# A change to a kernel

A Trainium2 kernel in Tile. Each change is traced through the code before it is run; then its result is given, and at the end why.

## The inputs

From the reference program:

~~~python
D_MODEL = 2048
BATCH = 1
SEQ = 256
DEPTH = 2
DEC_BATCH = 1
DEC_SEQ = 32
PAST_LEN = 128
CHUNK = 64
H_R = 8
DK = D_MODEL // 16
DV = D_MODEL // 8
QKW = H_R * DK
RV = H_R * DV
D_MLP = D_MODEL
G_MLP = 8
DG = D_MLP // G_MLP
GMLP_CHUNK = 128
ROPE_BASE = 10000.0
EPS = 1e-6
IN_SIZES = (QKW, QKW, RV, RV, D_MLP, D_MLP, D_MLP, D_MODEL, D_MODEL)
N_IN = QKW * 2 + RV * 2 + D_MLP * 3 + D_MODEL * 2
kernel_name = "retention_gmlp_gated_stream_step"
_drawn_inputs = setup_inputs
def setup_inputs(seed: int = 0) -> dict:
    key = jax.random.key(seed)
    ks = jax.random.split(key, 14)
    f32 = jnp.float32
    nrm = lambda k, shape, scale: jax.random.normal(k, shape, f32) * scale
    return {
        "x_prompt": nrm(ks[0], (BATCH, SEQ, D_MODEL), 1.0),
        "x_sample": nrm(ks[1], (DEC_BATCH, DEC_SEQ, D_MODEL), 1.0),
        "state_ret": nrm(ks[2], (DEPTH, DEC_BATCH, H_R, DK, DV), 0.5),
        "norm_g": 1.0 + nrm(ks[3], (DEPTH, D_MODEL), 0.02),
        "w_in": nrm(ks[4], (DEPTH, D_MODEL, N_IN), D_MODEL ** -0.5),
        "ws": nrm(ks[5], (DEPTH, G_MLP, GMLP_CHUNK, GMLP_CHUNK), GMLP_CHUNK ** -0.5),
        "ws_b": 1.0 + nrm(ks[6], (DEPTH, G_MLP, GMLP_CHUNK), 0.1),
        "ln_g": 1.0 + nrm(ks[7], (DEPTH, D_MLP), 0.02),
        "ln_b": nrm(ks[8], (DEPTH, D_MLP), 0.01),
        "w_ret_out": nrm(ks[9], (DEPTH, RV, D_MODEL), RV ** -0.5),
        "w_mlp_out": nrm(ks[10], (DEPTH, D_MLP, D_MODEL), D_MLP ** -0.5),
        "w_o": nrm(ks[11], (DEPTH, D_MODEL, D_MODEL), D_MODEL ** -0.5),
        "final_g": 1.0 + nrm(ks[12], (D_MODEL,), 0.02),
    }
def setup_inputs(seed=0):
    import zlib
    import numpy as np
    out = dict(_drawn_inputs(seed))
    spreads = {}
    factors = {'ln_g': 7.794, 'ln_b': 15.597, 'final_g': 8.454}
    for name, (base, spread) in spreads.items():
        noise = np.random.default_rng([zlib.crc32(name.encode()), seed]).standard_normal(out[name].shape)
        drawn = base * np.exp(spread * noise) if base else spread * noise
        out[name] = __import__('jax').numpy.asarray(drawn.astype(out[name].dtype))
    for name, factor in factors.items():
        out[name] = (out[name] * factor).astype(out[name].dtype)
    return out
~~~

## The kernel

This version passes the check below.

~~~python
from contextlib import ExitStack
import numpy as np
import concourse.bass as bass
import concourse.tile as tile
from concourse import mybir
from concourse._compat import with_exitstack
F32 = mybir.dt.float32
F32R = mybir.dt.float32r
I32 = mybir.dt.int32
AF = mybir.ActivationFunctionType
ALU = mybir.AluOpType
P = 128
DM = 2048
DEPTH = 2
TP = 256
TS = 32
T = TP + TS
PAST = 128
NK = DM // P
NPR = DM // 256
H = 8
DK = 128
EPS = 1e-6
BLK = (0, 128, 160)
TOK = ((0, 128), (1, 128), (2, 32))
Q0, K0, V0, GR0, U0, VM0, GM0, AR0, AM0 = 0, 4, 8, 16, 24, 32, 40, 48, 56
W_RET, W_MLP, W_O = 64, 72, 80
NPAIRS = 88
KP = 4
NPC = NK // KP
LOOK = 3
WARM = 5
RAW = 4
@with_exitstack
def trunk(ctx: ExitStack, tc: tile.TileContext, a, o):
    nc = tc.nc
    V, S, PE = nc.vector, nc.scalar, nc.tensor
    sb = ctx.enter_context(tc.tile_pool(name="sb", bufs=1))
    psw = ctx.enter_context(tc.tile_pool(name="psw", bufs=2, space=bass.MemoryType.PSUM))
    psx = ctx.enter_context(tc.tile_pool(name="psx", bufs=4, space=bass.MemoryType.PSUM))
    dr = ctx.enter_context(tc.tile_pool(name="dr", bufs=1, space=bass.MemoryType.DRAM))
    ctx.enter_context(tc.manual_schedule())
    def st(shape, tag, dt=F32, bufs=1):
        return sb.tile(shape, dt, tag=tag, name=tag, bufs=bufs)
    def aux():
        return psx.tile([P, 512], F32, tag="aux", name="aux")
    xs = dr.tile([P, NK, T], F32, name="xs", tag="xs")
    ident = st([P, P], "ident")
    ones = st([P, 4], "ones")
    fgv = st([P, 3], "fgv")
    cos = st([P, T], "cos")
    sin = st([P, T], "sin")
    kdec = st([P, H, 3], "kdec")
    qdec = st([P, H, TS], "qdec")
    ng = st([P, DEPTH, NK], "ng")
    fg = st([P, NK], "fg")
    zero = st([P, P], "so")
    qdh = [st([P, P], f"qdh{i}", F32R) for i in range(2)]
    qdl = [st([P, P], f"qdl{i}", F32R) for i in range(2)]
    w2s = [st([P, P], f"w2s{i}", F32R) for i in range(2)]
    mvl = st([P, 3, 2], "mvl")
    rst = st([P, 3], "rstok")
    def load(dst, src):
        nc.sync.dma_start(out=dst, in_=src)
    def rsqrt(src, n, tag):
        v = st([P, n], tag + "v", bufs=2)
        V.tensor_scalar(out=v, in0=src, scalar1=EPS, scalar2=None, op0=ALU.add)
        return newton(v, n, tag)
    def newton(v, n, tag, wide=None):
        y = st([P, n], tag + "y", bufs=2)
        t = st([P, n], tag + "t", bufs=2)
        V.tensor_scalar(out=t.bitcast(I32), in0=v.bitcast(I32), scalar1=1, scalar2=None,
                        op0=ALU.logical_shift_right)
        V.tensor_scalar(out=y.bitcast(I32), in0=t.bitcast(I32), scalar1=-1, scalar2=0x5F3759DF,
                        op0=ALU.mult, op1=ALU.add)
        for i in range(3):
            V.scalar_tensor_tensor(out=t, in0=y, scalar=-0.5, in1=y, op0=ALU.mult, op1=ALU.mult)
            V.tensor_tensor(out=t, in0=t, in1=v, op=ALU.mult)
            if i == 2 and wide is not None:
                shape = [P, n, wide.shape[2]]
                V.scalar_tensor_tensor(out=wide, in0=t.unsqueeze(2).to_broadcast(shape), scalar=1.5,
                                       in1=y.unsqueeze(2).to_broadcast(shape), op0=ALU.add, op1=ALU.mult)
                return wide
            V.scalar_tensor_tensor(out=y, in0=t, scalar=1.5, in1=y, op0=ALU.add, op1=ALU.mult)
        return y
    def to_hi(src, hi):
        S.copy(out=hi, in_=src)
    def to_lo(src, hi, lo):
        V.tensor_tensor(out=lo, in0=src, in1=hi.bitcast(F32), op=ALU.subtract)
    def mm3(out, lh, ll, rh, rl, start=True, stop=True):
        PE.matmul(out, lh, rh, start=start, stop=False)
        PE.matmul(out, lh, rl, start=False, stop=False)
        PE.matmul(out, ll, rh, start=False, stop=stop)
    HALF = slice(64, 128)
    ODD = (slice(32, 64), slice(96, 128))
    def fourfold(x):
        z4 = st([P, 2, P], "z4")
        S.copy(out=z4.rearrange("p j (r t) -> p j r t", r=4),
               in_=x[:, :, TP:T].unsqueeze(2).to_broadcast([P, 2, 4, TS]))
        return z4
    class Set:
        def __init__(self, phys):
            self.phys = phys
            self.hi, self.lo = [None] * NPR, [None] * NPR
        def alloc(self, c):
            self.hi[c] = st([P, 2, T], f"{self.phys}h{c}", F32R)
            self.lo[c] = st([P, 2, T], f"{self.phys}l{c}", F32R)
            return self.hi[c], self.lo[c]
    state = {}
    def prep_hi(hs, c, x, g):
        hi, lo = hs.alloc(c)
        for jj in range(2):
            kt = 2 * c + jj
            S.activation(out=hi[:, jj], in_=x[:, jj], func=AF.Copy, scale=g[:, kt:kt + 1])
    def prep_lo(hs, c, x, g):
        hi, lo = hs.hi[c], hs.lo[c]
        for jj in range(2):
            kt = 2 * c + jj
            V.scalar_tensor_tensor(out=lo[:, jj], in0=x[:, jj], scalar=g[:, kt:kt + 1],
                                   in1=hi[:, jj].bitcast(F32), op0=ALU.mult, op1=ALU.subtract)
    def add_sq(c, x):
        if c == 0:
            state["acc2"] = st([P, 2, T], "acc2")
            S.activation(out=state["acc2"], in_=x, func=AF.Square)
            yield
        else:
            sq = st([P, 2, T], "z", bufs=3)
            S.activation(out=sq, in_=x, func=AF.Square)
            yield
            V.tensor_tensor(out=state["acc2"], in0=state["acc2"], in1=sq, op=ALU.add)
    def rs_gen(last=None):
        acc = state["acc2"][:, 0]
        parts = [acc]
        if last is None:
            V.tensor_tensor(out=acc, in0=acc, in1=state["acc2"][:, 1], op=ALU.add)
            x4 = st([P, P], "wsr", bufs=2)
            V.tensor_copy(out=x4.rearrange("p (r t) -> p r t", r=4),
                          in_=acc[:, TP:T].unsqueeze(1).to_broadcast([P, 4, TS]))
            yield
            yield
        else:
            parts.append(last)
        p = aux()
        PE.matmul(p[:, 0:3], ident, ones[:, 1:4], start=True, stop=False)
        for n, x in enumerate(parts):
            for b in range(3):
                t = x4 if b == 2 and last is None else x[:, BLK[b]:BLK[b] + P]
                PE.matmul(p[:, b:b + 1], t, ones[:, 0:1],
                          start=False, stop=(n == len(parts) - 1 and b == 2))
        v = st([P, 3], "rsv")
        V.tensor_scalar(out=v, in0=p[:, 0:3], scalar1=1.0 / DM, scalar2=EPS, op0=ALU.mult, op1=ALU.add)
        if last is not None:
            y, t = st([P, 3], "rsy", bufs=2), st([P, 3], "rst", bufs=2)
            S.activation(out=t, in_=v, func=AF.Sqrt)
            V.reciprocal(out=y, in_=t)
            V.scalar_tensor_tensor(out=t, in0=y, scalar=-0.5, in1=y, op0=ALU.mult, op1=ALU.mult)
            V.tensor_tensor(out=t, in0=t, in1=v, op=ALU.mult)
            V.scalar_tensor_tensor(out=y, in0=t, scalar=1.5, in1=y, op0=ALU.add, op1=ALU.mult)
            dg = st([P, 3, P], "z", bufs=3)
            p = aux()
            for b, n in ((0, P), (1, P), (2, TS)):
                V.tensor_scalar(out=dg[:, b, 0:n], in0=ident[:, P - n:P], scalar1=y[:, b:b + 1], scalar2=None,
                                op0=ALU.mult)
                PE.matmul(p[:, b * P:b * P + n], state["ones"], dg[:, b, 0:n], start=True, stop=True)
            state["rs"] = p[:, 0:T]
            return
        yb = newton(v, 3, "rs", st([P, 3, P], "z", bufs=3))
        yield
        yield
        p = aux()
        PE.matmul(p[:, 0:128], yb[:, 0], ident, start=True, stop=True)
        PE.matmul(p[:, 128:256], yb[:, 1], ident, start=True, stop=True)
        PE.matmul(p[:, 256:288], yb[:, 2], ident[:, 96:128], start=True, stop=True)
        rs = st([P, T], "rsb")
        S.copy(out=rs, in_=p[:, 0:T])
        S.copy(out=rst, in_=yb[:, :, 0])
        yield
        state["rs"] = rs
        cr, sr = st([P, T], "cosr"), st([P, T], "sinr")
        V.tensor_tensor(out=cr, in0=cos, in1=rs, op=ALU.mult)
        V.tensor_tensor(out=sr, in0=sin, in1=rs, op=ALU.mult)
        state["cr"], state["sr"] = cr, sr
    def bc2(x):
        return x.unsqueeze(1).to_broadcast([P, 2, T])
    def scaled(ps, tag="z", bufs=3):
        z = st([P, 2, T], tag, bufs=bufs)
        V.tensor_tensor(out=z, in0=ps[:, :, 0:T], in1=bc2(state["rs"]), op=ALU.mult)
        return z
    def put_tokens(zt, src):
        V.transpose(out=zt[:, :, 0:8], in_=src[:, :, 0:TP].rearrange("p j (b t) -> p j b t", t=TS))
        V.transpose(out=zt[:, :, 8:12], in_=src[:, :, TP:T].unsqueeze(2).to_broadcast([P, 2, 4, TS]))
    def write_blocks(zt):
        zd = dr.tile([24, 32, 4, 32], F32, name="zd", tag="zd", bufs=3)
        for q in range(4):
            load(zd[:, :, q].rearrange("x t c -> t x c"), zt[32 * q:32 * q + 32])
        return zd
    def read_blocks(zd, dst):
        load(dst, zd.rearrange("(y b) t a c -> (b t) y (a c)", b=4))
    def write_tokens(zt):
        return write_blocks(zt.rearrange("p j b c -> p (j b) c"))
    def read_tokens(zd, dst):
        read_blocks(zd, dst.rearrange("p j b c -> p (j b) c"))
    def halves2(p):
        return p.rearrange("p (j c) -> p j c", j=2)
    def evac_vm(l, c, ps):
        if state.get("vml") != l:
            state["vml"] = l
            state["bst"] = st([P, 3, NPR, 6], "bst")
        bst = state["bst"]
        zt = st([P, 2, 12, TS], "zt")
        put_tokens(zt, ps)
        zd = write_tokens(zt)
        yield
        yield
        if c == 0:
            state["vmt"] = st([P, NPR, 2, 3, P], "vmacc")
        vmt = state["vmt"]
        read_tokens(zd, vmt[:, c])
        yield
        yield
        yield
        while "rs" not in state:
            yield
        for b in range(3):
            S.activation(out=vmt[:, c, :, b], in_=vmt[:, c, :, b], func=AF.Gelu, scale=rst[:, b:b + 1])
        yield
        for b in range(3):
            V.bn_stats(out=bst[:, b, c], in_=vmt[:, c, :, b])
        if c == NPR - 1:
            for b in range(3):
                V.bn_aggr(out=mvl[:, b], in_=bst[:, b].rearrange("p a s -> p (a s)"))
            state["ln"] = rsqrt(mvl[:, :, 1], 3, "ln")
    def load_sgu(l, g):
        if g == NPR:
            return
        lg, lb = st([P, 416], "c0", bufs=2)[:, 0:256], st([P, 256], "c1", bufs=2)
        load(lg, a["ln_g"][l, g].partition_broadcast(P))
        load(lb, a["ln_b"][l, g].partition_broadcast(P))
        bs = st([P, 384], "wh", bufs=2)[:, 0:T]
        load(bs, a["ws_b"][l, g].partition_broadcast(P))
        wr = st([P, P], "wsr", bufs=2)
        load(wr, a["ws"][l, g])
        wq = st([P, TS], "wsq", bufs=2)
        load(wq, a["ws_s"][l, g])
        state["sgu", g] = (lg, lb, bs, wr, wq)
    def sgu_gen(l, g):
        lg, lb, bs, wr, wq = state.pop(("sgu", g))
        while "ln" not in state:
            yield
        if g == 0:
            yield
        vmt, r = state["vmt"], state["ln"]
        if g == NPR - 1:
            state.pop("ln")
        V.memset(wr[64:128, 0:64], 0.0)
        w2 = st([P, 2, P], "wsp", F32R)
        to_hi(wr, w2[:, 0])
        wsk = st([P, TS], "wsk", F32R, bufs=2)
        to_hi(wq, wsk)
        for b in range(3):
            x = vmt[:, g, :, b]
            V.scalar_tensor_tensor(out=x, in0=x, scalar=mvl[:, b, 0:1], in1=halves2(lg),
                                   op0=ALU.subtract, op1=ALU.mult)
            V.scalar_tensor_tensor(out=x, in0=x, scalar=r[:, b:b + 1], in1=halves2(lb),
                                   op0=ALU.mult, op1=ALU.add)
            if b == 0:
                yield
                to_lo(wr, w2[:, 0], w2[:, 1])
                for q in ODD:
                    to_lo(wq[q], wsk[q], wsk[q])
        yield
        vh, vl = st([P, 2, 3, P], "vh", F32R, bufs=2), st([P, 2, 2, P], "vl", F32R, bufs=2)
        to_hi(vmt[:, g], vh)
        load(halves2(o["gv"][l, :, g * 256:g * 256 + 256]), vmt[0:TS, g, :, 2])
        load_sgu(l, g + 1)
        yield
        to_lo(vmt[:, g, :, 0:2], vh[:, :, 0:2], vl)
        to_lo(vmt[HALF, g, :, 2], vh[HALF, :, 2], vh[HALF, :, 2])
        yield
        while ("u", g) not in state:
            yield
        sg = st([P, 2, T], "rqh")
        ps_ = aux()
        for d in range(2):
            p = aux().rearrange("p (b h i) -> p b h i", b=2, h=2)
            for b in range(2):
                PE.matmul(p[:, b], vh[:, d, b], w2, start=True, stop=False)
                PE.matmul(p[:, b, 0], vl[:, d, b], w2[:, 0], start=False, stop=True)
            PE.matmul(ps_[:, d * TS:d * TS + TS], vh[:, d, 2], wsk, start=True, stop=True)
            x = sg[:, d, 0:TP].rearrange("p (b i) -> p b i", b=2)
            V.tensor_tensor(out=x, in0=p[:, :, 1], in1=bs[:, 0:TP].rearrange("p (b i) -> p b i", b=2), op=ALU.add)
            V.tensor_tensor(out=x, in0=p[:, :, 0], in1=x, op=ALU.add)
        V.tensor_tensor(out=sg[:, :, TP:T], in0=ps_[:, 0:2 * TS].rearrange("p (d i) -> p d i", d=2),
                        in1=bs[:, TP:T].unsqueeze(1).to_broadcast([P, 2, TS]), op=ALU.add)
        V.tensor_tensor(out=sg, in0=sg, in1=state.pop(("u", g)), op=ALU.mult)
        state["s", g] = sg
    def pre_vm(l, c):
        if c == 5:
            load_sgu(l, 0)
    def start_sgu(l, g):
        if g:
            start(sgu_gen(l, g - 1))
    def evac_u(l, g, ps):
        z = scaled(ps, "zu", 2)
        S.activation(out=z, in_=z, func=AF.Gelu)
        yield
        state["u", g] = z
    def evac_gm(l, g, ps):
        z = scaled(ps)
        S.activation(out=z, in_=z, func=AF.Silu)
        yield
        while ("s", g) not in state:
            yield
        V.tensor_tensor(out=z, in0=z, in1=state.pop(("s", g)), op=ALU.mult)
        hi, lo = state["mg"].alloc(g)
        to_hi(z, hi)
        yield
        to_lo(z, hi, lo)
    def evac_am(l, c, ps):
        z = scaled(ps)
        S.activation(out=z, in_=z, func=AF.Sigmoid)
        state["sig", c] = z
        return
        yield
    SIG = (("rqh", 1), ("rql", 1), ("rkh", 1), ("rkl", 1), ("zu", 2), ("zu", 2), ("z", 3), ("z", 3))
    def evac_ar(l, c, ps):
        z = scaled(ps, *SIG[c])
        S.activation(out=z, in_=z, func=AF.Sigmoid)
        state["sig", c] = z
        return
        yield
    def evac_mlp(l, c, ps):
        if c == 0:
            t = st([P, 8 * 768], "vmacc")
            n = NPR * 2 * T
            state["acc"] = t[:, 0:n].rearrange("p (c j t) -> p c j t", c=NPR, j=2)
            state["rows"] = t[:, n:n + 1536].rearrange("p (n j b c) -> p n j b c", n=2, j=2, b=3)
        V.tensor_tensor(out=state["acc"][:, c], in0=ps[:, :, 0:T], in1=state.pop(("sig", c)), op=ALU.mult)
        return
        yield
    def rotary(ps, tag, key):
        cr, sr = state["cr"], state["sr"]
        r = st([P, 2, T], "zu", bufs=2)
        t = st([P, 2, T], "z", bufs=3)
        V.tensor_tensor(out=r, in0=ps[:, :, 0:T], in1=bc2(cr), op=ALU.mult)
        bh = [64, 2, T]
        V.tensor_tensor(out=t[0:64], in0=ps[64:128, :, 0:T],
                        in1=sr[64:128].unsqueeze(1).to_broadcast(bh), op=ALU.mult)
        yield
        V.tensor_tensor(out=t[64:128], in0=ps[0:64, :, 0:T],
                        in1=sr[0:64].unsqueeze(1).to_broadcast(bh), op=ALU.mult)
        V.tensor_tensor(out=r, in0=r, in1=t, op=ALU.add)
        hi, lo = st([P, 2, T], tag + "h", F32R), st([P, 2, T], tag + "l", F32R)
        to_hi(r, hi)
        yield
        to_lo(r, hi, lo)
        state[key] = r, hi, lo
    def pre_q(l, hp):
        for h in (2 * hp, 2 * hp + 1):
            d = st([P, 416], "c0", bufs=2)
            load(d, a["dmask"][h])
            state["d", h] = d
    def evac_q(l, hp, ps):
        yield from rotary(ps, "rq", "q")
    def evac_k(l, hp, ps):
        yield from rotary(ps, "rk", "k")
        r, rh, rl = state["k"]
        q, qh, ql = state["q"]
        r4 = fourfold(r)
        zt = st([P, 2, 12, TS], "zt")
        put_tokens(zt, r)
        zd = write_tokens(zt)
        yield
        kf = state["rows"][:, 0]
        for jj in range(2):
            h = 2 * hp + jj
            p, p2 = aux(), aux()
            j0, j1 = slice(0, 128), slice(128, 256)
            mm3(p[:, 0:256], rh[:, jj, j0], rl[:, jj, j0], qh[:, jj, 0:256], ql[:, jj, 0:256])
            mm3(p[:, 256:384], rh[:, jj, j1], rl[:, jj, j1], qh[:, jj, j1], ql[:, jj, j1])
            PE.matmul(p2[:, 0:TS], r4[:, jj], q[:, jj, TP:T], start=True, stop=True)
            d = state.pop(("d", h))
            w = st([P, 2 * T], "z", bufs=3)
            V.tensor_tensor(out=w[:, 0:384], in0=p[:, 0:384], in1=d[:, 0:384], op=ALU.mult)
            V.tensor_tensor(out=w[:, 384:416], in0=p2[:, 0:TS], in1=d[:, 384:416], op=ALU.mult)
            V.tensor_tensor(out=w[:, 416:448], in0=q[:, jj, TP:T], in1=qdec[:, h], op=ALU.mult)
            wh, wl = st([P, 384], "wh", F32R, bufs=2), st([P, 384], "wl", F32R, bufs=2)
            w2 = w2s[jj][:, 0:TS]
            parts = ((w[:, 0:384], wh, wl), (w[:, 416:448], qdh[jj][:, 0:TS], qdl[jj][:, 0:TS]),
                     (w[HALF, 384:416], w2[HALF], w2[HALF]))
            for src, hi, lo in parts[:2]:
                to_hi(src, hi)
            to_hi(w[:, 384:416], w2)
            yield
            for src, hi, lo in parts:
                to_lo(src, hi, lo)
            state["w", h] = (wh, wl)
            if jj == 0:
                read_tokens(zd, kf)
        yield
        yield
        kh, kl = st([P, 2, 3, P], "kdh", F32R), st([P, 2, 2, P], "kdl", F32R)
        for jj in range(2):
            for b in range(3):
                dc = kdec[:, 2 * hp + jj, b:b + 1]
                S.activation(out=kh[:, jj, b], in_=kf[:, jj, b], func=AF.Copy, scale=dc)
        for jj in range(2):
            for b in range(3):
                q = HALF if b == 2 else slice(0, P)
                V.scalar_tensor_tensor(out=kl[:, jj, b] if b < 2 else kh[q, jj, b], in0=kf[q, jj, b],
                                       scalar=kdec[q, 2 * hp + jj, b:b + 1],
                                       in1=kh[q, jj, b].bitcast(F32), op0=ALU.mult, op1=ALU.subtract)
        state["kd"] = (kh, kl)
    def evac_v(l, h, ps):
        jj = h % 2
        zt = st([P, 2, 12, TS], "zt")
        put_tokens(zt, ps)
        zd = write_tokens(zt)
        yield
        yield
        s0 = st([P, 256], "c1", bufs=2)
        load(s0, a["s0"][l, h])
        vf = state["rows"][:, 1 - jj]
        read_tokens(zd, vf)
        yield
        yield
        yield
        s0h, s0l = st([P, 256], "s0h", F32R), st([P, 256], "s0l", F32R)
        vh, vl = st([P, 2, 3, P], "vh", F32R, bufs=2), st([P, 2, 2, P], "vl", F32R, bufs=2)
        for b in range(3):
            S.activation(out=vh[:, :, b], in_=vf[:, :, b], func=AF.Copy, scale=rst[:, b:b + 1])
        to_hi(s0, s0h)
        yield
        to_lo(s0, s0h, s0l)
        for b in range(2):
            V.scalar_tensor_tensor(out=vl[:, :, b], in0=vf[:, :, b], scalar=rst[:, b:b + 1],
                                   in1=vh[:, :, b].bitcast(F32), op0=ALU.mult, op1=ALU.subtract)
        for q in ODD:
            V.scalar_tensor_tensor(out=vh[q, :, 2], in0=vf[q, :, 2], scalar=rst[q, 2:3],
                                   in1=vh[q, :, 2].bitcast(F32), op0=ALU.mult, op1=ALU.subtract)
        yield
        while ("w", h) not in state or "kd" not in state:
            yield
        wh, wl = state.pop(("w", h))
        kh, kl = state["kd"]
        if jj:
            state.pop("kd")
        po, pq = aux(), aux()
        v0, v1, u0, u1 = vh[:, :, 0], vh[:, :, 1], vl[:, :, 0], vl[:, :, 1]
        pa, pb, pc = halves2(po[:, 0:256]), halves2(po[:, 256:512]), pq[:, 0:256]
        mm3(pa, wh[:, 0:128], wl[:, 0:128], v0, u0)
        mm3(pb, wh[:, 128:256], wl[:, 128:256], v0, u0, stop=False)
        mm3(pb, wh[:, 256:384], wl[:, 256:384], v1, u1, start=False)
        PE.matmul(halves2(pc), w2s[jj], vh[:, :, 2], start=True, stop=False)
        mm3(pc, qdh[jj], qdl[jj], s0h, s0l, start=False)
        bst = st([P, 3, 6], "gst", bufs=2)
        mv = st([P, 3, 2], "mvg", bufs=2)
        src = (po[:, 0:256], po[:, 256:512], pq[:, 0:256])
        for b in range(3):
            V.bn_stats(out=bst[:, b], in_=src[b])
        for b in range(3):
            V.bn_aggr(out=mv[:, b], in_=bst[:, b])
        y = rsqrt(mv[:, :, 1], 3, "gn")
        nb = st([P, 3], "gnb", bufs=2)
        V.scalar_tensor_tensor(out=nb, in0=mv[:, :, 0], scalar=-1.0, in1=y, op0=ALU.mult, op1=ALU.mult)
        yield
        on = st([P, 3, 256], "on")
        for b in range(3):
            S.activation(out=on[:, b], in_=src[b], func=AF.Identity, bias=nb[:, b:b + 1], scale=y[:, b:b + 1])
        p = aux()
        mm3(halves2(p[:, 0:256]), kh[:, jj, 0], kl[:, jj, 0], v0, u0, stop=False)
        mm3(halves2(p[:, 0:256]), kh[:, jj, 1], kl[:, jj, 1], v1, u1, start=False)
        PE.matmul(halves2(p[:, 256:512]), kh[:, jj, 2], vh[:, :, 2], start=True, stop=True)
        so = st([P, 2, 256], "so")
        S.copy(out=so[:, 0], in_=p[:, 0:256])
        V.scalar_tensor_tensor(out=so[:, 1], in0=s0, scalar=float(GAMMA[h] ** TS), in1=p[:, 256:512],
                               op0=ALU.mult, op1=ALU.add)
        yield
        load(o["sp"][l, h], so[:, 0])
        load(o["ss"][l, h], so[:, 1])
        zt = st([P, 24, TS], "zt")
        V.transpose(out=zt, in_=on.rearrange("p b (f t) -> p (b f) t", t=TS))
        zd = write_blocks(zt)
        yield
        yield
        zr = state["rows"][:, 1 - jj].rearrange("p j b c -> p (j b) c")
        read_blocks(zd, zr)
        yield
        yield
        yield
        state["on", h] = zr.rearrange("p (b j) t -> p j b t", b=3)
    def evac_gr(l, h, ps):
        z = scaled(ps)
        S.activation(out=z, in_=z, func=AF.Silu)
        yield
        while ("on", h) not in state:
            yield
        on = state.pop(("on", h))
        x = z[:, :, 0:TP].rearrange("p j (b t) -> p j b t", b=2)
        V.tensor_tensor(out=x, in0=x, in1=on[:, :, 0:2], op=ALU.mult)
        V.tensor_tensor(out=z[:, :, TP:T], in0=z[:, :, TP:T], in1=on[:, :, 2, 0:TS], op=ALU.mult)
        hi, lo = state["rg"].alloc(h)
        to_hi(z, hi)
        yield
        to_lo(z, hi, lo)
    def evac_ret(l, c, ps):
        z = state.pop(("sig", c))
        V.tensor_tensor(out=z, in0=ps[:, :, 0:T], in1=z, op=ALU.mult)
        V.tensor_tensor(out=z, in0=z, in1=state["acc"][:, c], op=ALU.add)
        hi, lo = state["mr"].alloc(c)
        to_hi(z, hi)
        yield
        to_lo(z, hi, lo)
    def load_x(l, c):
        if c < NPR:
            x = st([P, 2, T], "zu", bufs=2)
            load(x, (a["x"] if l == 0 else xs)[:, 2 * c:2 * c + 2])
            state["x", c] = x
    def pre_o(l, c):
        if c == 0:
            load_x(l, 0)
            load_x(l, 1)
    def evac_o(l, c, ps):
        x = state.pop(("x", c))
        V.tensor_tensor(out=x, in0=ps[:, :, 0:T], in1=x, op=ALU.add)
        if l + 1 < DEPTH:
            hs = state["h"]
            prep_hi(hs, c, x, ng[:, l + 1])
            sq = add_sq(c, x)
            next(sq)
            yield
            prep_lo(hs, c, x, ng[:, l + 1])
            run(sq)
            load(xs[:, 2 * c:2 * c + 2], x)
            if c == NPR - 1:
                state.pop("rs")
                start(rs_gen())
        else:
            if c == 0:
                state["yg"] = st([P, NPR, 2, T], "vmacc")
                state["ones"] = st([P, P], "so")
                V.memset(state["ones"], 1.0)
                S.activation(out=fgv, in_=mvl[:, :, 0], func=AF.Square)
                S.activation(out=fgv, in_=fgv, func=AF.Sqrt)
            scale_out(c, x, 0)
            scale_out(c, x, 1)
            sq = add_sq(c, x)
            next(sq)
            yield
            run(sq)
        load_x(l, c + 2)
    def run(gen):
        for _ in gen:
            pass
    def scale_out(c, x, jj):
        kt = 2 * c + jj
        S.activation(out=state["yg"][:, c, jj], in_=x[:, jj], func=AF.Copy, scale=fg[:, kt:kt + 1])
    def evac_last(jj, c, p):
        x, acc2 = state["x", c], state["acc2"]
        V.tensor_tensor(out=x[:, jj], in0=p, in1=x[:, jj], op=ALU.add)
        sq = st([P, 2, T], "z", bufs=3)[:, 0]
        V.tensor_tensor(out=sq, in0=x[:, jj], in1=x[:, jj], op=ALU.mult)
        if jj == 0:
            V.tensor_tensor(out=acc2[:, 0], in0=acc2[:, 0], in1=acc2[:, 1], op=ALU.add)
            V.tensor_tensor(out=acc2[:, 0], in0=acc2[:, 0], in1=sq, op=ALU.add)
        scale_out(c, x, jj)
        return sq
    jobs = []
    sets = {}
    for l in range(DEPTH):
        A, B = ("A", "B") if l % 2 == 0 else ("B", "A")
        hs, mg, rg, mr = Set(A), Set(B), Set(B), Set(A)
        sets[l] = (hs, mg, rg, mr)
        def job(pair, ops, fn, c, pre=None, l=l):
            jobs.append((l, pair, ops, fn, c, pre))
        for c in range(NPR):
            job(VM0 + c, hs, evac_vm, c, pre_vm)
        for g in range(NPR):
            job(U0 + g, hs, evac_u, g, start_sgu)
            if g:
                job(GM0 + g - 1, hs, evac_gm, g - 1)
        job(GM0 + NPR - 1, hs, evac_gm, NPR - 1, lambda l, g: start_sgu(l, NPR))
        job(AM0, hs, evac_am, 0)
        for c in range(NPR):
            if c + 1 < NPR:
                job(AM0 + c + 1, hs, evac_am, c + 1)
            job(W_MLP + c, mg, evac_mlp, c)
        for hp in range(H // 2):
            job(Q0 + hp, hs, evac_q, hp, pre_q)
            job(K0 + hp, hs, evac_k, hp)
            for jj in range(2):
                job(V0 + 2 * hp + jj, hs, evac_v, 2 * hp + jj)
            for jj in range(2):
                job(GR0 + 2 * hp + jj, hs, evac_gr, 2 * hp + jj)
        for c in range(NPR):
            job(AR0 + c, hs, evac_ar, c)
        for c in range(NPR):
            job(W_RET + c, rg, evac_ret, c)
        for c in range(NPR):
            job(W_O + c, mr, evac_o, c, pre_o)
    pieces = [(j, i) for j in range(2, len(jobs)) for i in range(NPC)]
    pieces = [(0, 0), (1, 0), (0, 1), (0, 2), (1, 1), (0, 3), (1, 2), (1, 3)] + pieces
    raws, halves = {}, {}
    def emit_raw(s):
        if s >= len(pieces):
            return
        j, i = pieces[s]
        l, pair = jobs[j][0], jobs[j][1]
        r = st([P, KP, 256], "raw", bufs=RAW)
        load(r, wsrc(l, pair)[:, i * KP:i * KP + KP])
        raws[s] = r
    def wsrc(l, pair):
        if pair < 64:
            return a["w_in"][l, pair]
        return a[("w_ret", "w_mlp", "w_o")[(pair - 64) // 8]][l, (pair - 64) % 8]
    def emit_hi(s):
        if s >= len(pieces):
            return
        h = st([P, KP, 256], "whi", F32R, bufs=LOOK + 2)
        to_hi(raws[s], h)
        halves[s] = (h, None)
    def emit_lo(s):
        if s >= len(pieces):
            return
        r, h = raws.pop(s), halves[s][0]
        lo = st([P, KP, 256], "wlo", F32R, bufs=LOOK + 1)
        to_lo(r, h, lo)
        halves[s] = (h, lo)
    active = []
    def start(gen):
        active.append(gen)
    def tick():
        for g in list(active):
            try:
                next(g)
            except StopIteration:
                active.remove(g)
    x0 = st([P, NPR, 2, T], "vmacc")
    hs0 = sets[0][0]
    def load0(c):
        load(x0[:, c], a["x"][:, 2 * c:2 * c + 2])
    def prep0(c):
        prep_hi(hs0, c, x0[:, c], ng[:, 0])
        prep_lo(hs0, c, x0[:, c], ng[:, 0])
    r0 = st([P, KP, 256], "raw", bufs=RAW)
    def load_r0(eng, k, n):
        eng.dma_start(out=r0[:, k:k + n], in_=wsrc(0, VM0)[:, k:k + n])
    S.dma_start(out=ng, in_=a["norm_g"])
    load_r0(S, 0, 1)
    load(x0[:, 0, 0], a["x"][:, 0])
    load(x0[:, 0, 1], a["x"][:, 1])
    load_r0(nc.sync, 1, 1)
    V.memset(zero, 0.0)
    V.memset(ones, 0.0)
    V.memset(ones[:, 0:1], 1.0)
    V.memset(mvl, 1.0)
    S.copy(out=fg[:, 0:1], in_=ones[:, 0:1])
    warm = aux()
    for _ in range(WARM):
        PE.matmul(warm[:, 0:P], zero, zero, start=True, stop=True)
    load_r0(nc.sync, 2, 2)
    load0(1)
    emit_raw(1)
    load0(2)
    load0(3)
    emit_raw(2)
    load0(4)
    load0(5)
    emit_raw(3)
    h0 = st([P, KP, 256], "whi", F32R, bufs=LOOK + 2)
    l0 = st([P, KP, 256], "wlo", F32R, bufs=LOOK + 1)
    for k in range(KP):
        c, jj = k // 2, k % 2
        if jj == 0:
            hs0.alloc(c)
        xh, xl, x, g = hs0.hi[c][:, jj], hs0.lo[c][:, jj], x0[:, c, jj], ng[:, 0, k:k + 1]
        S.activation(out=xh, in_=x, func=AF.Copy, scale=g)
        to_hi(r0[:, k], h0[:, k])
        V.scalar_tensor_tensor(out=xl, in0=x, scalar=g, in1=xh.bitcast(F32), op0=ALU.mult, op1=ALU.subtract)
        to_lo(r0[:, k], h0[:, k], l0[:, k])
    halves[0] = h0, l0
    emit_hi(1)
    emit_lo(1)
    prep0(2)
    prep0(3)
    emit_hi(2)
    emit_lo(2)
    prep0(4)
    prep0(5)
    emit_raw(4)
    load0(6)
    load0(7)
    emit_raw(5)
    for n, t in (("ident", ident), ("cos", cos), ("sin", sin), ("kdec", kdec), ("qdec", qdec),
                 ("final_g", fg)):
        load(t, a[n])
    emit_hi(3)
    emit_raw(6)
    tiles = {}
    last = len(jobs) - 1
    for s, (j, i) in enumerate(pieces):
        l, pair, ops, fn, c, pre = jobs[j]
        emit_hi(s + LOOK + 1)
        emit_lo(s + LOOK)
        emit_raw(s + LOOK + RAW)
        if s == 1:
            prep0(6)
            prep0(7)
        if i == 0:
            if j == last:
                tiles[j] = [aux(), aux()]
            else:
                ps = psw.tile([P, 2, 512], F32, tag="ps", name="ps")
                tiles[j] = [ps[:, 0], ps[:, 1], ps]
            hs, mg, rg, mr = sets[l]
            state["mg"], state["rg"], state["mr"] = mg, rg, mr
            if l + 1 < DEPTH:
                state["h"] = sets[l + 1][0]
            if pre is not None:
                pre(l, c)
        po = tiles[j]
        h, lo = halves.pop(s)
        def mm(k, jj):
            kt = i * KP + k
            xh, xl = ops.hi[kt // 2][:, kt % 2], ops.lo[kt // 2][:, kt % 2]
            cs = slice(jj * 128, jj * 128 + 128)
            mm3(po[jj][:, 0:T], h[:, k, cs], lo[:, k, cs], xh, xl,
                start=(kt == 0), stop=(kt == NK - 1))
        def mm_by_term(k):
            xh, xl = ops.hi[k // 2][:, k % 2], ops.lo[k // 2][:, k % 2]
            for w, x, first in ((h, xh, k == 0), (h, xl, False), (lo, xh, False)):
                for jj in range(2):
                    PE.matmul(po[jj][:, 0:T], w[:, k, jj * 128:jj * 128 + 128], x, start=first, stop=False)
        if j == last and i == NPC - 1:
            for jj in range(2):
                for k in range(KP):
                    mm(k, jj)
                last_sq = evac_last(jj, c, po[jj][:, 0:T])
        elif s == 0:
            for k in range(KP):
                mm_by_term(k)
        else:
            for k in range(KP):
                for jj in range(2):
                    mm(k, jj)
            if i == NPC - 1:
                start(fn(l, c, po[2]))
        tick()
        if 1 <= s < 5:
            for cc in (2 * s - 2, 2 * s - 1):
                start(add_sq(cc, x0[:, cc]))
        if s == 5:
            start(rs_gen())
        if s == 24:
            for q in qdh + qdl + w2s:
                S.copy(out=q, in_=zero)
    while active:
        tick()
    run(rs_gen(last_sq))
    yg, rs = state["yg"], state["rs"]
    for jj in range(2):
        V.tensor_tensor(out=yg[:, 0, jj], in0=rs, in1=yg[:, 0, jj], op=ALU.mult)
        load(o["y"][:, jj], yg[:, 0, jj])
    for c in range(1, NPR):
        V.tensor_tensor(out=yg[:, c], in0=bc2(rs), in1=yg[:, c], op=ALU.mult)
        load(o["y"][:, 2 * c:2 * c + 2], yg[:, c])
GAMMA = [1.0 - 2.0 ** (-5.0 - h) for h in range(H)]
def _consts():
    f = np.float32
    half = DK // 2
    inv = f(1) / np.power(f(10000), np.arange(half, dtype=f) / f(half))
    pos = np.concatenate([np.arange(TP), PAST + np.arange(TS)]).astype(f)
    ang = (inv[:, None] * pos[None, :]).astype(np.float64)
    c, s = np.cos(ang).astype(f), np.sin(ang).astype(f)
    g = np.array(GAMMA, dtype=np.float64)
    i = np.arange(TP)
    sc = DK ** -0.5
    jb, ib = np.arange(P)[:, None], i[None, :]
    causal = (ib // 64) >= (jb // 64)
    d = np.where(causal[None], g[:, None, None] ** np.abs(ib - jb)[None], 0.0) * sc
    kd = np.zeros((P, H, 3))
    p = np.arange(P)[:, None]
    for b in range(2):
        kd[:, :, b] = g[None, :] ** (TP - 1 - (p + b * P)) * sc
    kd[:, :, 2] = g[None, :] ** (TS - 1 - p % TS) * sc
    d = np.concatenate([d, d[:, :, :P], np.tile(d[:, :TS, :TS], (1, P // TS, 1))], -1)
    qd = g[None, :, None] ** (np.arange(TS)[None, None, :] + 1.0)
    return {
        "cos": np.concatenate([c, c], 0),
        "sin": np.concatenate([s, -s], 0),
        "dmask": d.astype(f),
        "kdec": kd.astype(f),
        "qdec": np.ascontiguousarray(np.broadcast_to(qd, (P, H, TS))).astype(f),
        "ident": np.eye(P, dtype=f),
    }
def kernel(**inputs):
    import concourse.bacc as _bacc
    from concourse.bass_utils import run_bass_kernel_spmd as _run
    x = {k: np.asarray(v) for k, v in inputs.items()}
    cc = np.ascontiguousarray
    def pmajor(v):
        return cc(np.moveaxis(v.reshape(v.shape[:-1] + (NK, P)), -1, 0))
    def wlay(w):
        n = w.shape[-1] // 256
        return cc(w.reshape(DEPTH, NK, P, n, 256).transpose(0, 3, 2, 1, 4))
    xt = np.concatenate([x["x_prompt"][0], x["x_sample"][0]], 0).T.reshape(NK, P, T)
    wsb = x["ws_b"]
    arrays = {
        "x": cc(xt.transpose(1, 0, 2)),
        "w_in": wlay(x["w_in"]),
        "w_ret": wlay(x["w_ret_out"]),
        "w_mlp": wlay(x["w_mlp_out"]),
        "w_o": wlay(x["w_o"]),
        "norm_g": pmajor(x["norm_g"]),
        "final_g": pmajor(x["final_g"]),
        "ws": cc(x["ws"].transpose(0, 1, 3, 2)),
        "ws_s": cc(np.tile(x["ws"].transpose(0, 1, 3, 2)[:, :, :TS, :TS], (1, 1, P // TS, 1))),
        "ws_b": cc(np.concatenate([wsb, wsb, wsb[:, :, :TS]], -1)),
        "ln_g": cc(x["ln_g"].reshape(DEPTH, NPR, 256)),
        "ln_b": cc(x["ln_b"].reshape(DEPTH, NPR, 256)),
        "s0": cc(x["state_ret"][:, 0]),
    }
    arrays.update(_consts())
    outs = {
        "y": (P, NK, T),
        "sp": (DEPTH, H, DK, 256),
        "ss": (DEPTH, H, DK, 256),
        "gv": (DEPTH, TS, DM),
    }
    nc = _bacc.Bacc("TRN2", target_bir_lowering=False, num_devices=1, dynamic_dma_scratch_size=1024)
    a, o = {}, {}
    for n, v in arrays.items():
        a[n] = nc.dram_tensor(f"in_{n}", v.shape, mybir.dt.from_np(v.dtype), kind="ExternalInput").ap()
    for n, shape in outs.items():
        o[n] = nc.dram_tensor(f"out_{n}", shape, F32, kind="ExternalOutput").ap()
    with tile.TileContext(nc) as tc:
        trunk(tc, a, o)
    r = _run(nc, [{f"in_{n}": v for n, v in arrays.items()}], core_ids=[0]).results[0]
    y = r["out_y"].transpose(2, 1, 0).reshape(T, DM)
    return (
        cc(y[None, :TP]),
        cc(y[None, TP:]),
        r["out_sp"][:, None],
        r["out_ss"][:, None],
        r["out_gv"][:, None],
    )
~~~

## The check

Each version is built for the chip and then run in the instruction-level simulator with its race detector on. The run must end, and the outputs must be finite and agree with the reference within bounds. A version can fail by a data race, a semaphore race, a deadlock, NaN or inf, wrong values, a read of memory that it has not written, or a refusal by the build. The simulator fills memory that was never written with NaN and refuses most reads of bytes that still belong to an earlier tile. Tile gives a tile its slot at its first write; tiles of one tag take their slots in the order in which the code first writes them, while other ready work may be reordered; a deadlock over slots is found when the kernel is built.

## Change 1, to the kernel above

~~~diff
--- before.py
+++ after.py
@@ -60,6 +60,7 @@
     w2s = [st([P, P], f"w2s{i}", F32R) for i in range(2)]
     mvl = st([P, 3, 2], "mvl")
     rst = st([P, 3], "rstok")
+    wsb = st([P, DEPTH, NPR, 2], "wsb")
     def load(dst, src):
         nc.sync.dma_start(out=dst, in_=src)
     def rsqrt(src, n, tag):
@@ -236,15 +237,13 @@
         lg, lb = st([P, 416], "c0", bufs=2)[:, 0:256], st([P, 256], "c1", bufs=2)
         load(lg, a["ln_g"][l, g].partition_broadcast(P))
         load(lb, a["ln_b"][l, g].partition_broadcast(P))
-        bs = st([P, 384], "wh", bufs=2)[:, 0:T]
-        load(bs, a["ws_b"][l, g].partition_broadcast(P))
         wr = st([P, P], "wsr", bufs=2)
         load(wr, a["ws"][l, g])
-        wq = st([P, TS], "wsq", bufs=2)
+        wq = st([P, P], "s0l")
         load(wq, a["ws_s"][l, g])
-        state["sgu", g] = (lg, lb, bs, wr, wq)
+        state["sgu", g] = (lg, lb, wr, wq)
     def sgu_gen(l, g):
-        lg, lb, bs, wr, wq = state.pop(("sgu", g))
+        lg, lb, wr, wq = state.pop(("sgu", g))
         while "ln" not in state:
             yield
         if g == 0:
@@ -255,7 +254,7 @@
         V.memset(wr[64:128, 0:64], 0.0)
         w2 = st([P, 2, P], "wsp", F32R)
         to_hi(wr, w2[:, 0])
-        wsk = st([P, TS], "wsk", F32R, bufs=2)
+        wsk = st([P, P], "s0h", F32R)
         to_hi(wq, wsk)
         for b in range(3):
             x = vmt[:, g, :, b]
@@ -277,23 +276,33 @@
         to_lo(vmt[:, g, :, 0:2], vh[:, :, 0:2], vl)
         to_lo(vmt[HALF, g, :, 2], vh[HALF, :, 2], vh[HALF, :, 2])
         yield
+        p, p2 = aux(), aux()
+        out = halves2(p)
+        PE.matmul(out, w2[:, 0], vh[:, :, 0:2].rearrange("p d b c -> p d (b c)"), start=True, stop=False)
+        PE.matmul(out, w2[:, 1], vh[:, :, 0:2].rearrange("p d b c -> p d (b c)"), start=False, stop=False)
+        PE.matmul(p, w2[:, 0], vl.rearrange("p d b c -> p (d b c)"), start=False, stop=True)
+        PE.matmul(halves2(p2[:, 0:256]), wsk, vh[:, :, 2], start=True, stop=True)
+        yield
+        sg = st([P, 768], "on")
+        S.activation(out=sg[:, 0:512], in_=p, func=AF.Identity, bias=wsb[:, l, g, 0:1])
+        S.activation(out=sg[:, 512:768], in_=p2[:, 0:256], func=AF.Identity, bias=wsb[:, l, g, 1:2])
+        zt = st([P, 24, TS], "zt")
+        V.transpose(out=zt, in_=sg.rearrange("p (x t) -> p x t", t=TS))
+        zd = write_blocks(zt)
+        yield
+        yield
+        zr = st([P, 6, P], "kdh")
+        read_blocks(zd, zr)
+        yield
+        yield
+        yield
         while ("u", g) not in state:
             yield
-        sg = st([P, 2, T], "rqh")
-        ps_ = aux()
-        for d in range(2):
-            p = aux().rearrange("p (b h i) -> p b h i", b=2, h=2)
-            for b in range(2):
-                PE.matmul(p[:, b], vh[:, d, b], w2, start=True, stop=False)
-                PE.matmul(p[:, b, 0], vl[:, d, b], w2[:, 0], start=False, stop=True)
-            PE.matmul(ps_[:, d * TS:d * TS + TS], vh[:, d, 2], wsk, start=True, stop=True)
-            x = sg[:, d, 0:TP].rearrange("p (b i) -> p b i", b=2)
-            V.tensor_tensor(out=x, in0=p[:, :, 1], in1=bs[:, 0:TP].rearrange("p (b i) -> p b i", b=2), op=ALU.add)
-            V.tensor_tensor(out=x, in0=p[:, :, 0], in1=x, op=ALU.add)
-        V.tensor_tensor(out=sg[:, :, TP:T], in0=ps_[:, 0:2 * TS].rearrange("p (d i) -> p d i", d=2),
-                        in1=bs[:, TP:T].unsqueeze(1).to_broadcast([P, 2, TS]), op=ALU.add)
-        V.tensor_tensor(out=sg, in0=sg, in1=state.pop(("u", g)), op=ALU.mult)
-        state["s", g] = sg
+        u = state.pop(("u", g))
+        V.tensor_tensor(out=u[:, :, 0:TP], in0=zr[:, 0:4].rearrange("p (d b) t -> p d (b t)", d=2),
+                        in1=u[:, :, 0:TP], op=ALU.mult)
+        V.tensor_tensor(out=u[:, :, TP:T], in0=zr[:, 4:6, 0:TS], in1=u[:, :, TP:T], op=ALU.mult)
+        state["s", g] = u
     def pre_vm(l, c):
         if c == 5:
             load_sgu(l, 0)
@@ -301,7 +310,7 @@
         if g:
             start(sgu_gen(l, g - 1))
     def evac_u(l, g, ps):
-        z = scaled(ps, "zu", 2)
+        z = scaled(ps, *(("zu", 2), ("zu", 2), ("rqh", 1), ("rql", 1))[g % 4])
         S.activation(out=z, in_=z, func=AF.Gelu)
         yield
         state["u", g] = z
@@ -692,7 +701,7 @@
     load0(7)
     emit_raw(5)
     for n, t in (("ident", ident), ("cos", cos), ("sin", sin), ("kdec", kdec), ("qdec", qdec),
-                 ("final_g", fg)):
+                 ("final_g", fg), ("ws_b", wsb)):
         load(t, a[n])
     emit_hi(3)
     emit_raw(6)
@@ -814,8 +823,8 @@
         "norm_g": pmajor(x["norm_g"]),
         "final_g": pmajor(x["final_g"]),
         "ws": cc(x["ws"].transpose(0, 1, 3, 2)),
-        "ws_s": cc(np.tile(x["ws"].transpose(0, 1, 3, 2)[:, :, :TS, :TS], (1, 1, P // TS, 1))),
-        "ws_b": cc(np.concatenate([wsb, wsb, wsb[:, :, :TS]], -1)),
+        "ws_s": cc(np.tile(x["ws"].transpose(0, 1, 3, 2)[:, :, :TS, :TS], (1, 1, P // TS, P // TS))),
+        "ws_b": cc(np.stack([wsb, np.tile(wsb[:, :, :TS], (1, 1, P // TS))], -1).transpose(2, 0, 1, 3)),
         "ln_g": cc(x["ln_g"].reshape(DEPTH, NPR, 256)),
         "ln_b": cc(x["ln_b"].reshape(DEPTH, NPR, 256)),
         "s0": cc(x["state_ret"][:, 0]),
~~~

### Trace

1. Hunks, in order.
   - `wsb = st([P, DEPTH, NPR, 2], "wsb")`: a new SBUF constant, 128 bytes per partition.
   - `load_sgu`: `bs` (tag `wh`) is dropped. `wq` becomes `[P, P]` F32 under tag `s0l`, one slot.
   - `sgu_gen` head: a four-element tuple; `wsk` becomes `[P, P]` F32R under `s0h`, one slot.
   - `sgu_gen` tail: weights are now stationary; two `aux` banks, then `sg` (`on`), `zt`, `zd` in DRAM, `zr` (`kdh`), and a product written in place into `u`.
   - `evac_u`: tags cycle `zu`, `zu`, `rqh`, `rql`.
   - Preamble: `("ws_b", wsb)` joins the loads.
   - Host: `ws_s` is tiled in both axes; `ws_b` is stacked and transposed.

2. Who writes `wsb`? The preamble `load(t, a[n])` precedes the piece loop. Host `wsb` is (2, 8, 128), and the tiled first 32 entries have the same shape. `np.stack(..., -1).transpose(2, 0, 1, 3)` gives (128, 2, 8, 2), equal to the tile. The bias `wsb[:, l, g, 0:1]` is `[P, 1]`, one value per output token, which is the layout an ACTIVATE takes. No use of the old `a["ws_b"][l, g]` remains. The host variable and the tile live in different functions.

3. The ticks decide every one-slot tag. With U0 on ticks 0-3, U_g starts at 8g-4 for g≥1, GM_g at 8g+8 for g<7, and GM7 at 60. `sgu_gen(l, g)` starts at 8g+4, and `start_sgu(l, NPR)` gives 60 for g=7, the same formula.
   Steps of the generator: n1 memset, `to_hi`, block 0; n2 lows and blocks 1, 2; n3 `vh`, `gv`, `load_sgu(l, g + 1)`; n4 lows of v; n5 matmuls; n6 `sg`, transpose, `write_blocks`; n8 `read_blocks`; n11 the product. So n1 is tick 8g+4 and n11 is 8g+14.
   For g=0: `evac_vm(7)` first runs at tick -1, and its seventh step sets `ln` at tick 5. The generator then spends `if g == 0: yield`, so n1 is tick 6, n5 10, n6 11, n8 13, n11 16.

4. Can `wsk` in `s0h` be overwritten while needed? For g=0 the PE read is at tick 10, and g=1 writes at tick 12. A middle g=3 reads at 32 and g=4 writes at 36. The single-slot `wsp` has the same interval. Closed by the matmuls at n5 being issued before the next n1.

5. `wq` in `s0l`: last read is `to_lo(wq[q], wsk[q], wsk[q])` at n2; the successor load is in `load_sgu(l, g + 1)` at n3. That load is read at the next n1, and its tile precedes no older use. In layer 1 the first `wq` comes at VM5, after layer 0's last `evac_v`. `evac_v` of the same layer starts after all MLP jobs. Closed in both directions.

6. `zt`, `on` and `kdh` have one slot each. `zt` was last used by `evac_vm(7)` at tick -1; the gate uses it at 11, 17, 25 and on. `on` is written and read within n6. `zr` lives 13 to 16 for g=0, and the next is written at 17 (n8 of g=1 is 12+7=19, so 17 was n6; either is after 16). For g=7 the span is 67 to 70. `evac_k` takes `kdh` much later. Each `zd` is read two ticks after its write, with a tile dependence between the two DMAs. The skill page on DMA says two DMAs are not ordered by queue, but here the semaphore on `zd` orders them.

7. Does `u` survive until the gate? u_g is written at U_g p3: 3 for g=0, 8g-1 otherwise. Its last reader is `evac_gm(g)`, which sees `state["s", g]` in the tick that sets it, since the gate generator stands earlier in `active`: tick 8g+14, or 16 for g=0.
   - `zu`: u4 at 31 needs u0 free (16); u5 at 39 needs u1 (22).
   - `rqh`: u6 at 47 needs u2 (30).
   - `rql`: u7 at 55 needs u3 (38); u7 is last read at 70.
   The old gate tile in `rqh` is gone, so no other owner exists while the gates run. Rotary and `load_x` take these tags only after the MLP jobs. At the layer boundary, the last `x` in `zu` is finished during VM0, long before u0.

8. The later gate delays `mg`. For g=7, `to_hi(z, hi)` is at tick 70 and `to_lo` at 71. MLP0 starts at 72 and reads pair 7 in its last piece, 75. Both halves are already written in program order. The `z` ring of three: gm7 at 63, am0 at 67, am1 at 71, am2 at 79. am2 needs gm7's slot, free after 71. `evac_mlp(0)` first writes `vmacc` at 75, after the last `vmt` reads at 63-64. No use follows a successor's first write, so no slot cycle appears.

9. Matmul arithmetic. `w2[:, 0]` is [j, i] and the moving `vh[:, :, 0:2]` is [j, d, (b c)], so the result is [i, d, (b c)]. The three terms are wh·vh, wl·vh and wh·vl, the product without low·low. The merge of b and c is legal, with stride 128 inside a `d` stride of 384. 512 fp32 columns fill one bank. `start=True` covers the whole bank, and the later terms accumulate over the same bytes, with `vl` flattened as (d b c), the same column order.
   The sample block: `wsk` rows 0-31 and 64-95 hold high, the others low; `vh[..., 2]` rows 0-63 hold high, 64-127 low. The four row groups give all four products. `wq` is tiled in columns too, so the 128 output rows repeat the 32 tokens, and the second bias column repeats likewise.
   The sample group uses its own bank `p2`.

10. Is the layout after the round trip right? `V.transpose` works in 32×32 blocks: zt[32q+t, x, c] = sg[32q+c, 32x+t]. `write_blocks` stores zd[x, t, q, c]. `read_blocks` gives zr[32b+t, y, 32a+c] = sg[32a+c, 128y+32b+t]: feature on partitions, token along free. y = 2d+b for 0-3, and y = 4+d for the sample. This matches `"p (d b) t -> p d (b t)"` of shape [P, 2, 256] and `zr[:, 4:6, 0:TS]` of shape [P, 2, 32]. Swapping d and b would be the natural mistake; `halves2(p)` with d outermost rules it out.

11. Engines and memory. ScalarE reads PSUM one tick after the matmuls and writes fp32 SBUF; VectorE transposes SBUF to SBUF and multiplies operands at partition 0. `out` and `in1` of the product are the same bytes exactly, not a partial overlap. `aux` has four banks and two are live, with no other `aux` user between `rs_gen` and AM. The gate's F32R operands come from `to_hi` and `to_lo`; its F32 tiles in shared tags are never matmul operands. SBUF shrinks: 128 bytes arrive while `wsq` and old `wsk` (512 bytes together) leave.

12. Weighing: no fault stands. The riskiest new access is the reuse of one-slot `s0h` for `wsk`, read by TensorE at tick 10 and rewritten at 12, closed by n5 preceding the next n1. Next is the late `mg` pair 7, closed by tick 71 before 75. The small remaining doubt is an operand form, such as the whole tile `p` as matmul output after a 3-D view of it. The forecast is that the change passes.

Verdict before the run: it passes the check (chance of passing: 88 in 100).

### Result

The version passed the check. It also gave the right result on a Trainium2 chip.

## Why change 1 passed

A near version deadlocked:

~~~text
DeadlockException: Deadlock detected!
Tile zu_1948 (needed by I-1949, InstTensorTensor from kernel.py::188) is waiting for a slot of tag 'zu' (without tag= or offset=, a tile's tag is its name) of pool 'sb' (bufs=2); all of that tag's slots are held by zu_1478, zu_1640.
Tile raw_1955 (needed by I-1956, InstDMACopy from kernel.py::65) is waiting for a slot of tag 'raw' (without tag= or offset=, a tile's tag is its name) of pool 'sb' (bufs=4); all of that tag's slots are held by raw_1801, raw_1839, raw_1878, raw_1920.
If the tiles on a line above must be live at the same time, raise bufs= for their tag or give some of them another tag.
  line 845, in kernel: with tile.TileContext(nc) as tc:
~~~

From that version to this one:

~~~diff
--- before.py
+++ after.py
@@ -311,5 +311,5 @@
             start(sgu_gen(l, g - 1))
     def evac_u(l, g, ps):
-        z = scaled(ps, "zu", 2)
+        z = scaled(ps, *(("zu", 2), ("zu", 2), ("rqh", 1), ("rql", 1))[g % 4])
         S.activation(out=z, in_=z, func=AF.Gelu)
         yield
~~~

The riskiest place is the life of the `u` tiles. `sgu_gen` now transposes, goes through DRAM and multiplies in place into `u` on its eleventh working step, and `evac_gm` reads that tile. With tick 0 at the first U0 piece, gate 0 starts working at tick 6, because of `while "ln" not in state` and `if g == 0: yield`, so u0 is last read at 16. u2 is first written at 15.

With `z = scaled(ps, "zu", 2)`, u2 is the third `zu` tile and needs u0's slot one tick before the code issues u0's last reads. Those reads stand later in the order, so the build finds a cycle. The message fits: a TensorTensor needs zu_1948 while zu_1478 and zu_1640, likely u0 and u1, hold both slots. The blocked `raw` tile is likely a consequence. Later gates would just fit: u_g is written at 8g-1 and u_(g-2) is last read at 8g-2.

The line with `(("zu", 2), ("zu", 2), ("rqh", 1), ("rql", 1))[g % 4]` gives four slots, so u4 at 31 follows u0's reads at 16. `rqh` is free because the old gate tile is gone. Before the change, two slots sufficed because gate 0 multiplied at tick 10. The slot rule comes from the message and the stated check.

The trace in hindsight. The forecast was right. Step 7 decided it: u0 free at 16, u4 at 31, and likewise for the other three slots. It did not test two slots, where u2 at 15 would fail.

Step 8 is false in "the last `vmt` reads at 63-64": gate 7 starts at 60, so `to_hi(vmt[:, g], vh)` and the `gv` load are at 62 and the `to_lo` lines at 63. The close against 75 stands. Step 6 wrote "the next is written at 17" for `kdh` and corrected it in place: it is 19.

Step 12 ranked `s0h` as riskiest; the near run shows the `u` rotation was. The result settles its doubt over the operand form of `p`.

To carry over. When a change makes a consumer finish later, recount slots for the tiles it reads, starting with the first trip, where an extra wait can push the last read past the write that reuses the slot even though later trips fit.
